# A change to a kernel

A Trainium2 kernel in raw Bass. Each change is traced through the code before it is run; then its result is given, and at the end why.

## The inputs

From the reference program:

~~~python
D_MODEL = 1024
BATCH = 1
SEQ = 512
DEPTH = 1
N_HEADS = 8
HEAD_DIM = 64
V_DIM = 2 * HEAD_DIM
ROPE_THETA = 10000.0
Q_BLOCK = 128
SSM_GROUP = 16
SSM_GROUPS = 32
SSM_WIDTH = SSM_GROUP * SSM_GROUPS
SSM_STATE = 64
DT_MIN = 0.001
DT_MAX = 0.1
D_FF = 2816
CONV_WIDTH = 3
EPS = 1e-6
QK_COLS = N_HEADS * 2 * HEAD_DIM
V_COLS = N_HEADS * V_DIM
GATE_COLS = 2 * D_MODEL
IN_COLS = 2 * QK_COLS + V_COLS + SSM_WIDTH + GATE_COLS
N_ATTN_HEADS = 8
ATTN_WIDTH = N_ATTN_HEADS * HEAD_DIM
DILATED_PATTERNS = ((128, 1), (512, 4), (2048, 16))
SPAN = 128
MAX_DILATION = 16
PAD_MULT = MAX_DILATION * SPAN
LRU_WIDTH = D_MODEL // 2
N_LRU_BLOCKS = 8
LRU_BLOCK = LRU_WIDTH // N_LRU_BLOCKS
CONV_WIDTH_2 = 4
LRU_C = 8.0
MIX_WIDTH = ATTN_WIDTH + LRU_WIDTH
IN_WIDTH = 3 * ATTN_WIDTH + 2 * LRU_WIDTH
D_FF_2 = 4 * D_MODEL
NORM_EPS = 1e-6
_drawn_inputs = setup_inputs
def setup_inputs(seed=0):
    out = dict(first_inputs(seed))
    for name, value in second_inputs(seed + 1).items():
        if name != "x":
            out[name + "_2"] = value
    return out
def setup_inputs(seed=0):
    import zlib
    import numpy as np
    out = dict(_drawn_inputs(seed))
    spreads = {}
    factors = {'q_norm_gain': 4.401,
     'k_norm_gain': 5.575,
     'lambda_q1': 64.0,
     'subln_gain': 3.762,
     'ssm_a_re': 64.0,
     'ssm_a_im': 32.296,
     'ssm_log_dt': 34.336,
     'ssm_b_re': 45.744,
     'ssm_b_im': 46.008,
     'ssm_c_re': 45.88,
     'ssm_c_im': 45.752,
     'b_glu': 49.986,
     'norm2_gain': 3.644,
     'conv_b': 3.052,
     'b_rgate_2': 64.0,
     'b_igate_2': 64.0,
     'mix_norm_pre_2': 7.285,
     'mix_norm_post_2': 8.0,
     'mlp_norm_pre_2': 8.0,
     'mlp_norm_post_2': 8.0,
     'conv_b_2': 8.0}
    for name, (base, spread) in spreads.items():
        noise = np.random.default_rng([zlib.crc32(name.encode()), seed]).standard_normal(out[name].shape)
        drawn = base * np.exp(spread * noise) if base else spread * noise
        out[name] = __import__('jax').numpy.asarray(drawn.astype(out[name].dtype))
    for name, factor in factors.items():
        out[name] = (out[name] * factor).astype(out[name].dtype)
    return out
~~~

## The kernel

This version passes the check below. Parts that the changes do not touch are left out, as marked.

~~~python
from contextlib import ExitStack
import concourse.bass as bass
from concourse import mybir
P = 128
T = 512
D = 1024
KT = D // P
HEADS = 8
QB = T // P
FF1 = 2816 // P
FF2 = 4096 // P
SSM_T = 512 // P
LANE_T = 2048 // P
# ... lines 14 to 16 left out
STEP = 8
NCH = T // STEP
GRP = 16
# ... lines 20 to 30 left out
SMALL = 221312
# ... lines 32 to 84 left out
for _n in UNITS:
# ... lines 86 to 92 left out
    TILES_AFTER.append(_o)
# ... lines 94 to 109 left out
def aux_order():
# ... lines 111 to 113 left out
    for h in range(HEADS + 2):
        g = h - 1
        if 0 <= g < HEADS:
            x.append(("vt", g))
            s += [("s", g, 0), ("s", g, 1)]
        if h >= 2:
            y.append(("pv", h - 2))
        if 0 <= g < HEADS:
            s += [("t", g, 0), ("t", g, 1)]
        if h < HEADS:
            x.append(("ssq_k", h))
        if h >= 2:
            y.append(("ssq_o", h - 2))
        if 0 <= g < HEADS:
            s += [("s", g, 2), ("s", g, 3)]
        if h < HEADS:
            x.append(("ssq_q", h))
# ... lines 131 to 133 left out
    for t in range(LRU_T):
        x.append(("rg", t))
        y.append(("ig", t))
    for j in range(PAIRS + 1):
        if j > 0:
            for i in (0, 2):
                s += [("p", j - 1, i), ("p", j - 1, i + 1), ("t2", j - 1, i), ("t2", j - 1, i + 1)]
            y.append(("pv2", j - 1))
        if j < PAIRS:
            x.append(("vt2", j))
# ... lines 144 to 148 left out
def build(nc, weights, x_dram, consts, rope, masks, params, ssm_b, ssm_c, lru_w, out):
    with ExitStack() as ctx:
        def sb(name, shape, dt=F32, scope=ctx):
            return scope.enter_context(nc.sbuf_tensor(name, shape, dt))
        def sem(name):
            return ctx.enter_context(nc.semaphore(name))
# ... lines 155 to 159 left out
        hid = sb("hid", [P, KT, T])
        with ExitStack() as s:
# ... lines 162 to 165 left out
        def small():
            at = SMALL
            for name, shape, dt, size in (("cst", [P, C_ROT], F32, 4 * C_ROT), ("msk", [P, N_MASK], BF16, 2 * N_MASK),
# ... lines 169 to 171 left out
                yield nc.alloc_sbuf_tensor_at(name, shape, dt, offset=at)
                at += -(-size // 32) * 32
        cst, msk, prm, lam_t, lcf, soft, blocks, gain_swapped, both = small()
        with ExitStack() as first:
            gates = sb("gates", [P, 16, T], scope=first)
            with ExitStack() as s:
                mix_lo_high = sb("mix_lo_high", [P, 4, T], F32R, scope=s)
            with ExitStack() as s:
                sq_lo = sb("sq_lo", [P, 3, T], F32R, scope=s)
            y5 = sb("y5", [P, SSM_T, T], scope=first)
            with ExitStack() as s:
                gt = sb("gt", [P, 2, LANE_T, STEP + 1, GRP], scope=s)
                toep = sb("toep", [P, 2 * LANE_T, P], scope=s)
                e_sb = sb("e_sb", [P, 2, LANE_T, P], scope=s)
                lane = sb("lane", [P, 24, LANE_T], scope=s)
                pw = sb("pw", [P, 2, STEP + 1, LANE_T], scope=s)
                m16 = sb("m16", [P, GRP], scope=s)
                skip = sb("skip", [P, SSM_T, GRP], scope=s)
            with ExitStack() as s:
                rtab = sb("rtab", [P, 2, T], scope=s)
                kq_raw = sb("kq_raw", [P, 2, T], scope=s)
                kq_rs = sb("kq_rs", [P, 3, T], scope=s)
                rope_a = sb("rope_a", [P, T], scope=s)
                kq_rot = sb("kq_rot", [P, 2, T], scope=s)
                kk = sb("kk", [P, 2, T], scope=s)
                qq = sb("qq", [P, 2, T], scope=s)
                v_raw = sb("v_raw", [P, T], scope=s)
                with ExitStack() as s2:
                    g_hi = sb("g_hi", [P, SSM_T, T], F32R, scope=s2)
                    g_lo = sb("g_lo", [P, SSM_T, T], F32R, scope=s2)
                    s_hi = sb("s_hi", [P, SSM_T, T], F32R, scope=s2)
                    s_lo = g_lo
                vv = sb("vv", [P, 2, QB, P], scope=s)
                pr = sb("pr", [P, 2, 2, T], scope=s)
# ... lines 206 to 211 stand in the diff
            act_hi = sb("act_hi", [P, 2, CHUNK, T], F32R, scope=s)
            act_lo = sb("act_lo", [P, 2, CHUNK, T], F32R, scope=s)
            cnv = sb("cnv", [P, 2, 2, T], scope=s)
            hsrc = sb("hsrc", [P, 2, T], scope=s)
            cu = sb("cu", [P, 2, T], scope=s)
        acc = sb("acc", [P, KT, T])
        with ExitStack() as s:
            mx2_hi = sb("mx2_hi", [P, KT, T], F32R, scope=s)
            mx2_lo = sb("mx2_lo", [P, KT, T], F32R, scope=s)
            xc = sb("xc", [P, LRU_T, T], scope=s)
            tt = sb("tt", [P, LRU_T, T], scope=s)
            lru_b = sb("lru_b", [P, 2, LRU_T, P], scope=s)
            kk2 = sb("kk2", [P, 2, T], scope=s)
            qq2 = sb("qq2", [P, 2, T], scope=s)
            v_raw2 = sb("v_raw2", [P, T], scope=s)
            vv2 = sb("vv2", [P, QB, P], scope=s)
            prob2 = sb("prob2", [P, 6, T], scope=s)
            soft2 = sb("soft2", [P, 2, 8], scope=s)
        ra, ii = acc[:, 0:4], acc[:, 4:8]
        pr2 = prob2[:, 0:4].rearrange("p (n c) t -> p n c t", c=2)
        pt2 = [a.rearrange("p c (b q) -> p c b q", q=P) for a in (prob2[:, 4:6], acc[:, 4:6])]
        with ExitStack() as s:
            act2_hi = sb("act2_hi", [P, 2, CHUNK, T], F32R, scope=s)
            act2_lo = sb("act2_lo", [P, 2, CHUNK, T], F32R, scope=s)
            rel = sb("rel", [P, T], scope=s)
            rstd_sq = sb("rstd_sq", [P, T], scope=s)
            nrm_t = sb("nrm_t", [P, T], scope=s)
        sq_sum = {n: rstd_sq if n == 5 else rstd for n in range(1, 7)}
        a5_hi, a5_lo = act2_lo[:, 1], act2_lo[:, 0]
        b_in = gates[:, 4:6, :].rearrange("p a t -> p (a t)").rearrange("p (s r m) -> p s r m", r=2, m=P)
        c_in = gates[:, 6:8, :]
        u_rows = pairs[:].rearrange("p a t -> p (a t)").rearrange("p (g c) -> p g c", c=NCH)
        mag_t = gates[:, 6:8, :].rearrange("p a t -> p (a t)").rearrange("p (n c) -> p n c", c=NCH)
        b_lane = hid[:, 4:6, :]
        c_eff = hid[:, 6, :].rearrange("p (r n c) -> p r n c", r=2, c=GRP)
        b_eff = hid[:, 7, :].rearrange("p (r n c) -> p r n c", r=2, c=GRP)
        turn_t = y5[:].rearrange("p a t -> p (a t)").rearrange("p (r n c) -> p r n c", r=2, c=NCH)
        e_lane = toep[:].rearrange("p (r n) m -> p r n m", r=2)
        gt_flat = gt[:].rearrange("p r n d c -> p (r n d c)")
        toep_flat = toep[:].rearrange("p g m -> p (g m)")
        e_flat = e_sb[:].rearrange("p r n m -> p (r n m)")
        vz = e_flat[:, 0:2 * LANE_T * NCH].rearrange("p (r n c) -> p r n c", r=2, c=NCH)
        v_m = e_flat[:, 2 * LANE_T * NCH:4 * LANE_T * NCH].rearrange("p (r n c) -> p r n c", r=2, c=NCH)
        y_tok = [a.rearrange("p (s m) -> p s m", s=STEP) for a in
                 (hid[:, 4:6, :].rearrange("p a t -> p (a t)"), hid[:, 6:8, :].rearrange("p a t -> p (a t)"))]
        states_t = turn_t
        kt = rstd[:].rearrange("p (s m) -> p s m", m=P)
        msk_raw = gates[:, 0:2, :].rearrange("p a t -> p (a t)")[:, 0:N_MASK]
        ones_first = gates[:, 2, 0:P]
        sq_first = gates[:, 8:16, :]
        sq_hi = [pairs_r[:, 2], pairs_r[:, 3], pairs_r[:, 0]]
        sq_full = nrm[:, 1]
        u_dram = nc.dram_tensor("u_dram", (2 * LANE_T, GRP, STEP, NCH), F32).ap()
        k_dram = nc.dram_tensor("k_dram", (2 * LANE_T, GRP, P), F32).ap()
        o_last = pairs_r[:, 2]
        o_slots = [0, 1, 2, 3, 4, 5, 7, 8, 9, 14, 10, 11, 12, 13, 6, None]
        def o_half(h, low):
            slot = o_slots[2 * h + low]
            return o_last if slot is None else o_split[:, slot]
        def mix_lo(m):
            return mix_lo_low[:, m] if m < 4 else mix_lo_high[:, m - 4]
        def mix(m):
            return gates[:, 8 + m]
        def psum(name, shape):
            return ctx.enter_context(nc.psum_tensor(name, shape, F32))
        pg = [psum(f"pg{b}", [P, T]) for b in range(2)]
        px, py = psum("px", [P, T]), psum("py", [P, T])
        ps = [psum(f"ps{b}", [P, 2, T]) for b in range(2)]
        w_landed = [sem(f"w_landed{s}") for s in range(RING)]
        hi_done = sem("hi_done")
        lo_in = [sem(f"lo_in{s}") for s in range(RING)]
        tile_done = sem("tile_done")
        pg_free = [sem(f"pg_free{b}") for b in range(2)]
        px_full, px_free = sem("px_full"), sem("px_free")
        py_full, py_free = sem("py_full"), sem("py_free")
        ps_full, ps_free = sem("ps_full"), [sem(f"ps_free{b}") for b in range(2)]
        src_done, xhi_done, xlo_done = sem("src_done"), sem("xhi_done"), sem("xlo_done")
        x_landed = [sem(f"x_landed{n}") for n in range(4)]
        m_landed = sem("m_landed")
        c_landed, p_landed, s_landed, r_landed, l_landed, x2_landed = (
            sem(n) for n in ("c_landed", "p_landed", "s_landed", "r_landed", "l_landed", "x2_landed"))
        stored = sem("stored")
        sum_high, sum_low = sem("sum_high"), sem("sum_low")
# ... lines 295 to 302 stand in the diff
        sums_low, blocks_made = [sem("k_low"), sem("q_low"), sem("o_low")], sem("blocks_made")
        gelu_done, gate_done = sem("gelu_done"), sem("gate_done")
        act_c, dve_c = sem("act_c"), sem("dve_c")
        roped, maxed, combed, o_sq, o_done = (sem(n) for n in ("roped", "maxed", "combed", "o_sq", "o_done"))
        rs_k, rs_q, rs_o = sem("rs_k"), sem("rs_q"), sem("rs_o")
        cnv_act, silu_done, res_done = sem("cnv_act"), sem("silu_done"), sem("res_done")
        fin_mul, fin_pe, fin_act, fin_pool, fin_done = (sem(n) for n in ("fin_mul", "fin_pe", "fin_act", "fin_pool", "fin_done"))
        half_sum, half_ln = sem("half_sum"), sem("half_ln")
        xc_act, xc_done, la_done, tt_dve, tt_act, lru_h = (sem(n) for n in ("xc_act", "xc_done", "la_done", "tt_dve", "tt_act", "lru_h"))
        pv2_hi, cnv_done, gelu2_done, acc_done = sem("pv2_hi"), sem("cnv_done"), sem("gelu2_done"), sem("acc_done")
        ident = cst[:, C_ID:C_ID + P]
        ones = cst[:, C_ONES:C_ONES + P]
        block_ones = cst[:, C_BLK:C_BLK + P]
        mult = cst[:, C_MULT:C_MULT + T]
        ident_b = msk[:, M_ID:M_ID + P]
        def par(name, i=0):
            a, w = PARAMS[name]
            return prm[:, a + i:a + i + 1]
        def pars(name):
            a, w = PARAMS[name]
            return prm[:, a:a + w]
        def cc(i):
            return cst[:, i:i + 1]
        def lows(u):
# ... lines 327 to 338 left out
        halves = [slice(0, HALF), slice(HALF, T)]
# ... lines 340 to 345 left out
        def _(sp):
            for n in range(4):
                sp.dma_start(hid[:, 2 * n:2 * n + 2], x_dram[:, 2 * n:2 * n + 2]).then_inc(x_landed[n], 16)
# ... lines 349 to 368 left out
            for t in range(SSM_T):
                evacuated(sp, ("u", t))
                sp.dma_start(u_dram.rearrange("g i s c -> (g i) (s c)")[P * t:P * t + P], hid[:, t]).then_inc(u_out, 16)
# ... lines 372 to 374 left out
            for r in range(STEP):
                sp.dma_start(u_rows[GRP * r:GRP * r + GRP], u_dram[:, :, STEP - 1 - r, :].rearrange("g i c -> i g c"))\
# ... lines 377 to 379 left out
            sp.wait_ge(kt_made, 1)
            sp.dma_start(k_dram.rearrange("(s j) i m -> (j i) s m", j=STEP), kt).then_inc(k_out, 16)
            sp.wait_ge(toep_zero, 1)
            sp.wait_ge(k_out, 16)
            for r in range(STEP):
                sp.dma_start(toep[GRP * r:GRP * r + GRP, :, GRP * (STEP - 1 - r):P],
                             k_dram[:, :, 0:GRP * (r + 1)].rearrange("g i m -> i g m")).then_inc(k_in, 16)
# ... lines 387 to 412 left out
            for half, cols in enumerate(halves):
                for k in FIN_ORDER:
# ... lines 415 to 420 left out
                    sp.dma_start(out[:, k, cols], hid[:, k, cols]).then_inc(stored, 16)
            sp.wait_ge(stored, 16 * 2 * KT)
        @block.gpsimd
        def _(pool):
# ... lines 425 to 431 left out
            pool.memset(toep[:], 0.0).then_inc(toep_zero, 1)
            for v in range(11, len(UNITS)):
                lo(v, v % RING)
            for half, cols in enumerate(halves):
                for k in range(ON_PE, ON_PE + ON_POOL):
                    pool.wait_ge(fin_mul, KT * half + FIN_ORDER.index(k) + 1)
                    pool.tensor_tensor(hid[:, k, cols], hid[:, k, cols], acc[:, k, cols], ALU.add).then_inc(fin_pool, 1)
        @block.tensor
        def _(pe):
# ... lines 441 to 533 left out
            def into_turns(half):
                for r in range(2):
                    bank = flat(s_use((("er", half), r)))
                    pe.wait_ge(e_made, r + 1)
                    for n in range(LANE_T // 2):
                        last = pe.transpose(bank[:, P * n:P * n + P], e_lane[:, r, LANE_T // 2 * half + n, :], ident)
                    last.then_inc(ps_full, 1)
            def chunk_inputs():
                ps_read(pe, (("er", 1), 0))
                ps_read(pe, (("er", 1), 1))
                pe.wait_ge(u_in, 16 * STEP)
                for r in range(2):
                    bank = flat(s_use(("e", r)))
                    for n in range(LANE_T):
                        for h in range(2):
                            last = pe.matmul(bank[64 * h:64 * h + 64, NCH * n:NCH * n + NCH],
                                             e_sb[:, r, n, 64 * h:64 * h + 64], u_rows[:, 2 * n + h, :], start=True, stop=True)
                    last.then_inc(ps_full, 1)
            def kernels():
                x_use("kt")
                pe.wait_ge(g_made, 1)
                for t in range(SSM_T):
                    for r in range(2):
                        for q in range(4):
                            n = 4 * t + q
                            last = pe.matmul(px[32 * q:32 * q + 32, P * t:P * t + P], b_lane[:, r, 32 * n:32 * n + 32],
                                             gt[:, r, n, 0:STEP, :].rearrange("p d c -> p (d c)"), start=r == 0, stop=r == 1)
                last.then_inc(px_full, 1)
# ... lines 562 to 580 stand in the diff
                ps_read(pe, ("y", half))
                for step in range(STEP):
                    last = pe.transpose(flat(bank)[:, P * step:P * step + P], y_tok[half][:, step, :], ident)
                last.then_inc(ps_full, 1)
            behind = {2: [lambda: into_turns(0)], 3: [lambda: into_turns(1)], 4: [kernels], 5: [chunk_inputs],
                      10: [lambda: chunk_outputs(0), lambda: chunk_outputs(1)],
                      11: [lambda: output_turns(0), lambda: output_turns(1)]}
            first_pair()
            input_turns()
            for t in range(2, SSM_T):
                named(("u", t), XH, XL)
            for n, g in enumerate(GATES_FIRST):
                named(("gate", g), XH, XL)
                for step in behind.get(n, ()):
                    step()
            def scores(h, i):
                bank, w = s_use(("s", h, i)), P * (i + 1)
                pe.wait_ge(roped, 2 * h + 2)
                for c in range(2):
                    r = slice(64 * c, 64 * c + 64)
                    pe.matmul(bank[:, c, 0:w], qq[r, h % 2, P * i:P * i + P], kk[r, h % 2, 0:w], start=True, stop=False)
                for c in range(2):
                    last = pe.matmul(bank[:, c, P * i:w], ident_b, msk[:, M_TRI:M_TRI + P], start=False, stop=True)
                last.then_inc(ps_full, 1)
# ... lines 605 to 723 left out
            def last_sum(half, part):
                cols = halves[half]
                if part == 0:
# ... lines 727 to 731 left out
                    pe.matmul(sum_bank[half][:, cols], ones, sq_sum[6][:, cols], start=True, stop=False)
                else:
                    pe.wait_ge(sq_done, KT * 5 + KT + half)
                    pe.matmul(sum_bank[half][:, cols], ones, sqr[:, (KT - 1) % 2, cols], start=False, stop=True)                        .then_inc(half_sum, 1)
            def last_unit(name):
# ... lines 737 to 739 left out
                for half, cols in enumerate(halves):
                    bank = last_bank[half]
                    for k in range(KT):
# ... lines 743 to 745 left out
                        xh, xl = act2_hi[:, 1, k, cols], act2_lo[:, 1, k, cols]
                        pe.matmul(bank[:, cols], wh, xh, start=k == 0, stop=False)
                        pe.matmul(bank[:, cols], wh, xl, start=False, stop=False)
                        last = pe.matmul(bank[:, cols], wl, xh, start=False, stop=k == KT - 1)
# ... lines 750 to 782 left out
            def scores2(j, i):
                bank, w = s_use(("p", j, i)), P * (i + 1)
                for c in range(2):
                    r = slice(64 * c, 64 * c + 64)
# ... lines 787 to 797 left out
            def values2(j, i):
# ... lines 799 to 801 left out
                for b in range(i + 1):
                    for c in range(2):
                        r = slice(64 * c, 64 * c + 64)
# ... lines 805 to 861 left out
            def residual(k, half):
# ... lines 863 to 868 left out
                pe.matmul(fin_banks[half][k][:, halves[half]], ident, hid[:, k, halves[half]], start=True, stop=False)
# ... lines 870 to 886 left out
        def _(act):
            sent = {}
            def put(ins, s):
                ins.then_inc(s, 1)
                sent[s.name] = sent.get(s.name, 0) + 1
                return sent[s.name]
            def hi(u):
# ... lines 894 to 899 left out
                act.activation(w_hi[:, s], w_raw[:, s], ACT.Copy)
                put(act.activation(w_lo[:, s], w_raw[:, s], ACT.Copy, scale=-1.0), hi_done)
# ... lines 902 to 912 left out
            def split_hi(group, k, dst, src):
                act.wait_ge(src_done, SRC[group] + k + 1)
                put(act.activation(dst, src, ACT.Copy), xhi_done)
# ... lines 916 to 921 left out
            def high_of_sum(n):
                act.wait_ge(sq_read, adds_until(n + 1))
                put(act.activation(pairs_r[:, 2], sq_sum[n][:], ACT.Copy), sum_high)
# ... lines 925 to 934 left out
            for k in range(KT):
                act.wait_ge(x_landed[k // 2], 16)
                put(act.activation(sq_first[:, k], hid[:, k], ACT.Square), sq_done)
# ... lines 938 to 940 left out
            put(act.activation(w_hi[:, 0], w_raw[:, 0], ACT.Copy), hi_done)
# ... lines 942 to 944 left out
            put(act.activation(w_hi[:, 1], w_raw[:, 1], ACT.Copy), hi_second)
# ... lines 946 to 948 left out
            for k in range(KT):
                split_hi("norm1", k, x_hi[:, k], nrm[:, k % 2])
                if k in (0, 2, 4):
                    u = k // 2 + 1
                    put(act.activation(w_lo[:, u], w_raw[:, u], ACT.Copy, scale=-1.0), hi_done)
                if k in (1, 3):
                    u = k // 2 + 2
                    act.wait_ge(w_landed[u], 16)
                    act.activation(w_hi[:, u], w_raw[:, u], ACT.Copy)
# ... lines 958 to 965 left out
            for t in range(SSM_T):
                if t > 0:
                    ahead(("u", t))
                a = done(("u", t))
                free(act.activation(hid[:, t].rearrange("p (s c) -> p s c", c=NCH), a.rearrange("p (c s) -> p s c", s=STEP),
                                    ACT.Copy), ("u", t))
                if t == 1:
                    for r in range(2):
                        act.activation(b_lane[:, r], ps_ready(act, ("bt", r))[:, 0, :], ACT.Copy)\
                            .then_inc(ps_free[SUSE[("bt", r)] % 2], 1)
            act.activation(blocks[:, 0], ones, ACT.Copy)
            act.activation(blocks[:, 1], block_ones, ACT.Copy).then_inc(blocks_made, 1)
            def gate(g):
                ahead(("gate", g))
                free(act.activation(gates[:, g], done(("gate", g)), ACT.Sigmoid), ("gate", g))
            for n, g in enumerate(GATES_FIRST):
                gate(g)
                if n in (2, 3):
                    for r in range(2):
                        use = (("er", n - 2), r)
                        act.activation(e_sb[:, r, LANE_T // 2 * (n - 2):LANE_T // 2 * (n - 1), :].rearrange("p n m -> p (n m)"),
                                       ps_ready(act, use)[:].rearrange("p a t -> p (a t)"), ACT.Copy)\
                            .then_inc(ps_free[SUSE[use] % 2], 1)
# ... lines 989 to 994 stand in the diff
                        bank = ps_ready(act, use)
                        for h in range(2):
                            ins = act.activation(y_tok[half].rearrange("p s (w h c) -> p h w s c", h=2, c=GRP)[:, h],
                                                 bank[:, h, :].rearrange("p (w s c) -> p w s c", s=STEP, c=GRP), ACT.Copy)
                        ins.then_inc(ps_free[SUSE[use] % 2], 1)
                if n == 11:
                    for half in range(2):
                        use = ("yt", half)
                        bank = ps_ready(act, use)
                        for t in range(2):
                            ins = act.activation(y5[:, 2 * half + t].rearrange("p (c s) -> p s c", s=STEP),
                                                 bank[:].rearrange("p a t -> p (a t)").rearrange("p (s a c) -> p a s c", s=STEP, c=NCH)[:, t],
                                                 ACT.Gelu_apprx_tanh)
                        ins.then_inc(ps_free[SUSE[use] % 2], 1)
            ps_read(act, ("yt", 0))
            ps_read(act, ("yt", 1))
            for t in range(SSM_T):
                put(act.activation(g_hi[:, t], y5[:, t], ACT.Copy), xhi_done)
            act.dma_start(rtab[:], rope).then_inc(r_landed, 16)
            def exps(use, dst, w, i, negmax, sums):
                act.wait_ge(maxed, EXPS[use] + 1)
                bank = ps_ready(act, use)
                for c in range(2):
# ... lines 1018 to 1024 left out
            def turned(h, i):
                w = P * (i + 1)
                bank = ps_ready(act, ("t", h, i))
                act.activation(pt[:, 0:i + 1, P * i:w], bank[:, 0, 0:w].rearrange("p (j q) -> p j q", q=P), ACT.Copy)\
                    .then_inc(ps_free[SUSE[("t", h, i)] % 2], 1)
            def kq_out(h, name, n, gain):
# ... lines 1031 to 1034 left out
                free(act.activation(kq_raw[:, n], a, ACT.Copy), (name, h))
# ... lines 1036 to 1045 left out
            def glu(m):
# ... lines 1047 to 1049 left out
                free(act.activation(hid[:, m], a, ACT.Sigmoid, bias=par("b_glu", m)), ("glu", m))
            def late_gate(g):
                free(act.activation(gates[:, g], done(("gate", g)), ACT.Copy), ("gate", g))
# ... lines 1053 to 1055 left out
            free(act.activation(v_raw[:], done(("v", 0)), ACT.Copy), ("v", 0))
# ... lines 1057 to 1068 left out
            def o_high(h):
# ... lines 1070 to 1072 left out
                put(act.activation(o_half(h, 0), hid[:, h], ACT.Copy), xhi_done)
            for h in range(1, HEADS + 2):
# ... lines 1075 to 1079 left out
                if attends:
                    px_ready(("vt", g))
                    act.activation(vv[:, g % 2], px[:].rearrange("p (j d) -> p j d", d=P), ACT.Copy).then_inc(px_free, 1)
# ... lines 1083 to 1093 left out
                if h >= 2:
                    py_ready(("pv", h - 2))
                    put(act.activation(sq_hi[2] if h <= HEADS else nrm[:, 0], py[:], ACT.Square), o_sq)
                    act.activation(hid[:, h - 2], py[:], ACT.Copy).then_inc(py_free, 1)
# ... lines 1098 to 1116 left out
                if h < HEADS:
                    ahead(("v", h))
                    free(act.activation(v_raw[:], done(("v", h)), ACT.Copy), ("v", h))
# ... lines 1120 to 1126 left out
            for g in GATES_LAST:
                evacuated(act, ("gate", g))
                act.activation(gates[:, g], gates[:, g], ACT.Sigmoid).then_inc(gate_done, 1)
            for m in range(KT):
                ahead(("attn", m))
                if m >= 2:
                    if m == 2:
                        act.wait_ge(xlo_done, SPLIT["o"] + KT)
                    act.dma_start(hid[:, m - 2], x_dram[:, m - 2]).then_inc(x2_landed, 16)
                split_hi("mix", m, mix_hi[:, m], mix(m))
                if m >= KT - 2:
                    act.dma_start(hid[:, m], x_dram[:, m]).then_inc(x2_landed, 16)
            ln_and_exp()
            for m in range(KT):
                ahead(("out", m))
                evacuated(act, ("out", m))
                square(2, m, hid[:, m])
# ... lines 1144 to 1148 left out
            for kind, c in order:
# ... lines 1150 to 1169 left out
                else:
                    if (kind, c) == order[-1]:
                        ln_and_exp()
                    for m in range(KT):
                        ahead(("down", c, m))
                        if (kind, c) == order[-1]:
                            evacuated(act, ("down", c, m))
                            square(3, m, hid[:, m])
# ... lines 1178 to 1194 left out
            def turned2(j, i):
                w = P * (i + 1)
                bank = ps_ready(act, ("t2", j, i))
                act.activation(pt2[i % 2][:, :, 0:i + 1, :], bank[:, :, 0:w].rearrange("p c (b q) -> p c b q", q=P), ACT.Copy)\
# ... lines 1199 to 1204 left out
            def values2(j):
                px_ready(("vt2", j))
                act.activation(vv2[:], px[:].rearrange("p (b d) -> p b d", d=P), ACT.Copy).then_inc(px_free, 1)
            for j in range(PAIRS + 1):
# ... lines 1209 to 1241 left out
                if g >= 0:
                    py_ready(("pv2", g))
                    put(act.activation(mx2_hi[:, g], py[:], ACT.Copy), pv2_hi)
# ... lines 1245 to 1249 left out
            for m in range(KT):
                ahead(("out2", m))
                put(act.activation(x_hi[:, m], hid[:, m], ACT.Copy, scale=par("mlp_pre", m)), xhi_done)
                a = done(("out2", m))
                square(4, m, a)
                put(act.activation(a5_hi[:, m], a, ACT.Copy, scale=both[:, m:m + 1]), xhi_done)
                free(act.activation(acc[:, m], a, ACT.Copy), ("out2", m))
# ... lines 1257 to 1259 left out
            for k in range(KT):
                act.wait_ge(res_done, k + 1)
                put(act.activation(x_hi[:, k], hid[:, k], ACT.Copy, scale=par("mlp_pre", k)), xhi_done)
            order = ffn_order(FF2)
            for kind, c in order:
                a, b = chunks_of(FF2)[c]
                if kind == "up":
                    if c >= 2:
                        act.wait_ge(tile_done, TILE[("down2", c - 2, KT - 1)] + 1)
                    for i in range(a, b):
# ... lines 1270 to 1276 left out
                        if 0 <= i - 2 < KT:
                            square(5, i - 2, hid[:, i - 2])
# ... lines 1279 to 1282 left out
                else:
                    if (kind, c) == order[-1]:
                        ln_and_exp()
                    for m in range(KT):
                        ahead(("down2", c, m))
                        if c == 0:
                            free(act.activation(acc[:, m], done(("down2", c, m)), ACT.Copy), ("down2", c, m))
# ... lines 1290 to 1292 left out
            for half, cols in enumerate(halves):
                act.wait_ge(acc_done, half + 1)
                act.wait_ge(sq_read, adds_until(6) + KT - 3)
                put(act.activation(sqr[:, (KT - 1) % 2, cols], acc[:, KT - 1, cols], ACT.Square), sq_done)
                act.wait_ge(half_sum, half + 1)
                act.activation(rstd[:, cols], sum_bank[half][:, cols], ACT.Ln, bias=cc(C_EPS), scale=1.0 / D).then_inc(half_ln, 1)
                act.wait_ge(half_ln, half + 1)
                put(act.activation(sum_bank[half][:, cols], rstd[:, cols], ACT.Exp, scale=-0.5), rstd_ready)
            for half, cols in enumerate(halves):
                for k in range(ON_PE):
                    act.wait_ge(fin_pe, ON_PE * half + k + 1)
                    act.activation(hid[:, k, cols], fin_banks[half][k][:, cols], ACT.Copy).then_inc(fin_act, 1)
        @block.vector
        def _(dve):
            sent = {}
            def put(ins, s):
                ins.then_inc(s, 1)
                sent[s.name] = sent.get(s.name, 0) + 1
                dve.wait_ge(s, sent[s.name])
# ... lines 1312 to 1319 left out
            def tt_(out_, a, b, op=ALU.mult):
                return dve.tensor_tensor(out_, a, b, op)
# ... lines 1322 to 1325 left out
            def split_lo(n, dst, src, hi_):
                dve.wait_ge(xhi_done, n + 1)
                put(tt_(dst, src, hi_.bitcast(F32), ALU.subtract), xlo_done)
# ... lines 1329 to 1334 left out
            def low_of_sum(n):
                dve.wait_ge(sum_high, SPLIT_SUMS.index(n) + 1)
                put(tt_(pairs_r[:, 3], sq_sum[n][:], pairs_r[:, 2].bitcast(F32), ALU.subtract), sum_low)
            def scaled(group, m, gain, n, last=KT - 1):
                put(ts(nrm[:, m % 2], hid[:, m], par(gain, m), ALU.mult), src_done)
                for k in ([m - 1] if m > 0 else []) + ([m] if m == last else []):
                    if k == last:
                        low_of_sum(n)
                    split_lo(SPLIT[group] + k, x_lo[:, k], nrm[:, k % 2], x_hi[:, k])
# ... lines 1344 to 1361 left out
            link(ts(L(L_N), L(L_N), BIG, ALU.subtract))
# ... lines 1363 to 1367 left out
            dve.tensor_tensor(w_lo[:, 0], w_raw[:, 0], w_hi[:, 0].bitcast(F32), ALU.subtract).then_inc(lo_first, 1)
            root_ready(1)
            for k in range(KT + 1):
                if k < KT:
                    put(stt(nrm[:, k % 2], hid[:, k], par("norm1", k), rstd[:]), src_done)
# ... lines 1373 to 1401 left out
            link(tt_(L(L_T1), L(L_T1), L(L_T2), ALU.subtract))
# ... lines 1403 to 1408 left out
            def square_of(c, n, qc, qn):
# ... lines 1410 to 1412 left out
                tt_(L(qc), L(qc), L(L_T3), ALU.subtract)
# ... lines 1414 to 1419 left out
            for n in (1, 2, 4):
                def top(i):
                    return pw[:, i, n:n + 1, :].broadcast_to([P, n, LANE_T])
                low_re, low_im = pw[:, 0, 1:n + 1], pw[:, 1, 1:n + 1]
                t0 = gt_flat[:, 0:n * LANE_T].rearrange("p (d n) -> p d n", n=LANE_T)
                t1 = gt_flat[:, P:P + n * LANE_T].rearrange("p (d n) -> p d n", n=LANE_T)
# ... lines 1426 to 1429 left out
                tt_(pw[:, 0, n + 1:2 * n + 1], pw[:, 0, n + 1:2 * n + 1], t0, ALU.subtract)
                link(tt_(pw[:, 1, n + 1:2 * n + 1], pw[:, 1, n + 1:2 * n + 1], t1, ALU.add))
            def powers(i, d):
                return pw[:, i, 0:d].rearrange("p d (n o) -> p n d o", o=1).broadcast_to([P, LANE_T, d, GRP])
            def spread(a, d):
                return a.rearrange("p n (o c) -> p n o c", o=1).broadcast_to([P, LANE_T, d, GRP])
            def narrow(wide):
                return wide.rearrange("p r (n h c) -> p r n h c", h=2, c=GRP)
# ... lines 1438 to 1443 left out
            e_re, e_im = (e_lane[:, r].rearrange("p n (d c) -> p n d c", c=GRP) for r in range(2))
            e_t = gt_flat[:, 0:LANE_T * P].rearrange("p (n d c) -> p n d c", n=LANE_T, c=GRP)
            put(times(e_re, e_t, powers(0, STEP), spread(b_eff[:, 0], STEP), powers(1, STEP), spread(b_eff[:, 1], STEP),
                      ALU.subtract), e_made)
            put(times(e_im, e_t, powers(0, STEP), spread(b_eff[:, 1], STEP), powers(1, STEP), spread(b_eff[:, 0], STEP),
                      ALU.add), e_made)
            c_wide = narrow(c_in)
            c_raw = gt_flat[:, 0:T].rearrange("p (r n c) -> p r n c", r=2, c=GRP)
            c_t = gt_flat[:, T:2 * T].rearrange("p (r n c) -> p r n c", r=2, c=GRP)
            def scalar(i):
                return lane[:, i, :].rearrange("p (n o) -> p n o", o=1).broadcast_to([P, LANE_T, GRP])
# ... lines 1455 to 1461 left out
            tt_(c_eff[:, 0], c_eff[:, 0], c_t[:, 0], ALU.subtract)
            link(stt(c_eff[:, 1], c_eff[:, 1], -1.0, c_t[:, 1], ALU.mult, ALU.subtract))
            for half in range(2):
                lanes_of = slice(LANE_T // 2 * half, LANE_T // 2 * (half + 1))
                g_re, g_im = gt[:, 0, lanes_of], gt[:, 1, lanes_of]
                g_t = y5[:].rearrange("p a t -> p (a t)")[:, 0:LANE_T // 2 * (STEP + 1) * GRP]\
                    .rearrange("p (n d c) -> p n d c", d=STEP + 1, c=GRP)
                w_re, w_im = (powers(r, STEP + 1)[:, lanes_of] for r in range(2))
                c_re, c_im = (spread(c_eff[:, r], STEP + 1)[:, lanes_of] for r in range(2))
                link(times(g_re, g_t, w_re, c_re, w_im, c_im, ALU.add))
                last = times(g_im, g_t, w_re, c_im, w_im, c_re, ALU.subtract)
                if half == 0:
                    link(last)
                else:
                    put(last, g_made)
# ... lines 1477 to 1483 left out
            for k in range(6):
                n = 1 << k
                def at_n(i):
                    return lane[:, i, :].rearrange("p (t o) -> p t o", o=1).broadcast_to([P, LANE_T, n])
                old_c, old_s = turn_t[:, 0, :, 0:n], turn_t[:, 1, :, 0:n]
                new_c, new_s = turn_t[:, 0, :, n:2 * n], turn_t[:, 1, :, n:2 * n]
                t0 = gates[:, 4, 0:LANE_T * n].rearrange("p (t n) -> p t n", n=n)
                t1 = gates[:, 5, 0:LANE_T * n].rearrange("p (t n) -> p t n", n=n)
# ... lines 1492 to 1495 left out
                tt_(new_c, new_c, t0, ALU.subtract)
# ... lines 1497 to 1500 left out
                if k == 3:
                    link(dve.tensor_reduce(m16[:], ident.rearrange("p (j c) -> p c j", c=GRP), AX.X, ALU.add))
                    link(tt_(skip[:], m16[:].rearrange("p (o c) -> p o c", o=1).broadcast_to([P, SSM_T, GRP]),
                             pars("ssm_d").rearrange("p (s o) -> p s o", o=1).broadcast_to([P, SSM_T, GRP])))
                    px_read(dve, "kt")
                    put(tt_(kt[:, :, 0:GRP], kt[:, :, 0:GRP], skip[:], ALU.add), kt_made)
            link(tt_(L(L_M8), L(L_MAG), L(L_MAG)))
            link(tt_(L(L_M8), L(L_M8), L(L_M8)))
            link(tt_(L(L_M8), L(L_M8), L(L_M8)))
            link(dve.tensor_copy(mag_t, lane[:, L_M8, :].rearrange("p (n o) -> p n o", o=1).broadcast_to([P, LANE_T, NCH])))
            link(dve.memset(mag_t[:, :, 0:1], 0.0))
            def lanes(bank):
                return bank[:].rearrange("p a t -> p (a t)").rearrange("p (n c) -> p n c", c=NCH)
            co, si = turn_t[:, 0], turn_t[:, 1]
            ps_ready(dve, ("e", 1))
            in_re, in_im = (lanes(ps_ready(dve, ("e", r))) for r in range(2))
            tt_(vz[:, 0], in_re, co)
            tt_(v_m[:, 1], in_re, si).then_inc(ps_free[0], 1)
            tt_(vz[:, 1], in_im, co)
            tt_(v_m[:, 0], in_im, si).then_inc(ps_free[1], 1)
            ps_read(dve, ("e", 0))
            ps_read(dve, ("e", 1))
            tt_(vz[:, 0], vz[:, 0], v_m[:, 0], ALU.add)
            link(tt_(vz[:, 1], vz[:, 1], v_m[:, 1], ALU.subtract))
            for r in range(2):
                flow = vz[:, r].rearrange("p n c -> p (n c)")
                last = dve.tensor_tensor_scan(flow, mag_t.rearrange("p n c -> p (n c)"), flow, 0.0, ALU.mult, ALU.add)
            put(last, scanned)
            tt_(v_m[:, 0], vz[:, 0], co)
            link(tt_(v_m[:, 1], vz[:, 1], co))
            tt_(vz[:, 0], vz[:, 0], si)
# ... lines 1532 to 1539 stand in the diff
            link(ts(lam_t[:, 6:7], par("subln"), 1.0 - LAM_INIT, ALU.mult))
            dve.wait_ge(lane_act, 4)
            link(ts(lcf[:, 2], lcf[:, 1], 2.0, ALU.add))
            link(dve.reciprocal(lcf[:, 2], lcf[:, 2]))
            link(tt_(lcf[:, 2], lcf[:, 2], lcf[:, 1]))
            link(tt_(lcf[:, 3], lcf[:, 2], lcf[:, 2]))
            link(ts(lcf[:, 4], lcf[:, 3], 1.0 / 17, ALU.mult))
            for n in (15, 13, 11, 9, 7, 5, 3):
                link(stt(lcf[:, 4], lcf[:, 4], 1.0 / n, lcf[:, 3], ALU.add, ALU.mult))
            link(stt(lcf[:, 4], lcf[:, 4], 1.0, lcf[:, 2], ALU.add, ALU.mult))
            link(ts(lcf[:, 5], pars("lru"), -1.0, ALU.mult, 0.0, ALU.max))
            link(stt(lcf[:, 5], lcf[:, 4], 2.0, lcf[:, 5], ALU.mult, ALU.add))
            link(ts(lcf[:, 6], lcf[:, 5], 8.0, ALU.mult))
            link(ts(lcf[:, 7], lcf[:, 5], -8.0, ALU.mult))
            for t in range(SSM_T):
                split_lo(SPLIT["g"] + t, g_lo[:, t], y5[:, t], g_hi[:, t])
            for m in range(SSM_T):
                evacuated(dve, ("glu", m))
                put(tt_(y5[:, m], y5[:, m], hid[:, m]), src_done)
            for m in range(SSM_T):
                split_lo(SPLIT["s"] + m, s_lo[:, m], y5[:, m], s_hi[:, m])
            def maximum(use, w, i, s):
                bank = ps_ready(dve, use)
                put(dve.tensor_reduce(s[:, i % 2, 0:2], bank[:, :, 0:w], AX.X, ALU.max, negate=True), maxed)
# ... lines 1564 to 1579 left out
            def o_low(h):
                split_lo(SPLIT["o"] + h, o_half(h, 1), hid[:, h], o_half(h, 0))
            def sums_rest(h, n, src):
                link(tt_(sq_full, src, src))
                put(tt_(sq_lo[:, n], sq_full, sq_hi[n].bitcast(F32), ALU.subtract), sums_low[n])
# ... lines 1585 to 1587 left out
            def o_rest(h):
                py_read(dve, ("pv", h))
                sums_rest(h, 2, hid[:, h])
# ... lines 1591 to 1598 left out
            def ssm_out(n):
                for m in (2 * n, 2 * n + 1):
                    free(tt_(mix(m), done(("ssm", m)), gates[:, 8 + m]), ("ssm", m))
# ... lines 1602 to 1612 left out
            for h in range(1, HEADS + 2):
# ... lines 1614 to 1637 left out
                if h >= 2:
                    py_read(dve, ("pv", h - 2))
                    dve.wait_ge(rs_o, h - 1)
                    put(stt(hid[:, h - 2], hid[:, h - 2], lam_t[:, 6:7], kq_rs[:, 2]), o_done)
# ... lines 1642 to 1655 left out
            for m in range(KT + 1):
                if m < KT:
                    if m in GATES_LAST:
                        dve.wait_ge(gate_done, m - GATES_LAST[0] + 1)
                    free(tt_(nrm[:, m % 2], done(("attn", m)), gates[:, m]), ("attn", m))
# ... lines 1661 to 1665 left out
            for m in range(KT):
                free(tt_(hid[:, m], hid[:, m], done(("out", m)), ALU.add), ("out", m))
# ... lines 1668 to 1681 left out
            for kind, c in order:
# ... lines 1683 to 1699 left out
                else:
                    for m in range(KT):
                        if c > 0:
                            evacuated(dve, ("down", c - 1, m))
                        free(tt_(hid[:, m], hid[:, m], done(("down", c, m)), ALU.add), ("down", c, m))
# ... lines 1705 to 1754 left out
            for j in range(1, PAIRS + 1):
# ... lines 1756 to 1789 left out
                if g >= 0:
                    dve.wait_ge(pv2_hi, g + 1)
                    tt_(mx2_lo[:, g], py[:], mx2_hi[:, g].bitcast(F32), ALU.subtract).then_inc(py_free, 1)
                    py_read(dve, ("pv2", g))
            def gained_lo(n, dst, src, gain, hi_):
                dve.wait_ge(xhi_done, n + 1)
                put(stt(dst, src, gain, hi_.bitcast(F32), ALU.mult, ALU.subtract), xlo_done)
            for m in range(KT):
                gained_lo(SPLIT["early"] + 2 * m, x_lo[:, m], hid[:, m], par("mlp_pre", m), x_hi[:, m])
# ... lines 1799 to 1806 left out
            def norm4_lo(k):
                gained_lo(SPLIT["norm4"] + k, x_lo[:, k], hid[:, k], par("mlp_pre", k), x_hi[:, k])
            for m in range(KT):
                link(stt(nrm_t[:], acc[:, m], par("mix_post", m), rstd[:]))
                put(tt_(hid[:, m], hid[:, m], nrm_t[:], ALU.add), res_done)
# ... lines 1812 to 1850 left out
            def last_tile(half):
                name, cols = ("down2", 3, KT - 1), halves[half]
                dve.wait_ge(tile_done, TILE[name] + 1 + half)
                put(tt_(acc[:, KT - 1, cols], acc[:, KT - 1, cols], last_bank[half][:, cols], ALU.add), acc_done)
            last_tile(0)
            for half, cols in enumerate(halves):
                root_ready(6 + half)
                for n, k in enumerate(FIN_ORDER):
                    put(stt(acc[:, k, cols], acc[:, k, cols], par("mlp_post", k), sum_bank[half][:, cols]), fin_mul)
                    if (half, n) == (0, 0):
                        last_tile(1)
                put(tt_(hid[:, KT - 1, cols], hid[:, KT - 1, cols], acc[:, KT - 1, cols], ALU.add), fin_done)
# ... lines 1863 to 1911 left out
def _parameters(i):
    import numpy as np
    def cols(a):
        return np.asarray(a).reshape(-1, P).T
    def lanes(a):
        return np.asarray(a).reshape(LANE_T, P).T
# ... lines 1918 to 1920 left out
    parts = {
        "norm1": cols(i["norm1_gain"][0]), "norm2": cols(i["norm2_gain"][0]),
        "mix_pre": cols(i["mix_norm_pre_2"][0]), "mix_post": cols(i["mix_norm_post_2"][0]),
        "mlp_pre": cols(i["mlp_norm_pre_2"][0]), "mlp_post": cols(i["mlp_norm_post_2"][0]),
        "qg": cols(np.tile(i["q_norm_gain"][0], 2)), "kg": cols(np.tile(i["k_norm_gain"][0], 2)),
        "subln": cols(i["subln_gain"][0]), "lam": lam,
        "cw": np.concatenate([cols(i["conv_w"][0][j]) for j in range(3)], axis=1), "cb": cols(i["conv_b"][0]),
        "b_glu": cols(i["b_glu"][0]), "ssm_d": cols(i["ssm_d"][0]),
        "a_re": lanes(i["ssm_a_re"][0]), "a_im": lanes(i["ssm_a_im"][0]),
        "log_dt": lanes(np.repeat(i["ssm_log_dt"][0], 64)),
        "cw2": np.concatenate([cols(i["conv_w_2"][0][j]) for j in range(4)], axis=1), "cb2": cols(i["conv_b_2"][0]),
        "b_r": cols(i["b_rgate_2"][0]), "b_i": cols(i["b_igate_2"][0]), "lru": cols(i["lru_lambda_2"][0]),
# ... lines 1933 to 1937 left out
    c = np.zeros((P, 2, LANE_T, 32), np.float32)
# ... lines 1939 to 1948 left out
    return out, b, c.reshape(P, 2, LANE_T * 32), lru
def kernel(**inputs):
# ... lines 1951 to 1961 left out
    args = [nc.dram_tensor(n, a.shape, mybir.dt.from_np(a.dtype), kind="ExternalInput").ap() for n, a in arrays.items()]
    args.append(nc.dram_tensor("out", (P, KT, T), F32, kind="ExternalOutput").ap())
# ... lines 1964 to 1966 left out
~~~

## The check

Each version is built for the chip and then run in the instruction-level simulator with its race detector on. The run must end, and the outputs must be finite and agree with the reference within bounds. A version can fail by a data race, a semaphore race, a deadlock, NaN or inf, wrong values, a read of memory that it has not written, or a refusal by the build. The simulator fills memory that was never written with NaN and refuses most reads of bytes that still belong to an earlier tile.

## Change 1, to the kernel above

~~~diff
--- before.py
+++ after.py
@@ -206,6 +206,8 @@
                 pa = sb("pa", [P, 2, T], scope=s)
                 pt = sb("pt", [P, QB, T], scope=s)
             o_split = sb("o_split", [P, 15, T], F32R, scope=first)
+            with ExitStack() as s:
+                gs = sb("gs", [P, 2, LANE_T, P], scope=s)
             mix_hi = sb("mix_hi", [P, KT, T], F32R, scope=first)
             mix_lo_low = sb("mix_lo_low", [P, 4, T], F32R, scope=first)
         with ExitStack() as s:
@@ -295,8 +297,8 @@
         sq_done, sq_read, rstd_ready = sem("sq_done"), sem("sq_read"), sem("rstd_ready")
         both_made, h5_read = sem("both_made"), sem("h5_read")
         lane_act, lane_dve, lam_dve = sem("lane_act"), sem("lane_dve"), sem("lam_dve")
-        e_made, g_made, scanned, states, toep_zero, kt_made = (
-            sem(n) for n in ("e_made", "g_made", "scanned", "states", "toep_zero", "kt_made"))
+        e_made, g_made, scanned, states, stacked, toep_zero, kt_made = (
+            sem(n) for n in ("e_made", "g_made", "scanned", "states", "stacked", "toep_zero", "kt_made"))
         u_out, u_in, k_out, k_in = (sem(n) for n in ("u_out", "u_in", "k_out", "k_in"))
         swapped = [sem("swapped_k"), sem("swapped_q")]
         ones_made, lo_first, hi_second = sem("ones_made"), sem("lo_first"), sem("hi_second")
@@ -562,19 +564,17 @@
             def chunk_outputs(half):
                 bank = flat(s_use(("y", half)))
                 pe.wait_ge(states, 1)
+                pe.wait_ge(stacked, 4)
                 pe.wait_ge(k_in, 16 * STEP)
                 for w in range(4):
                     group = []
                     for h, side in ((0, 0), (1, 1), (1, 0), (0, 1)):
                         m = 4 * (2 * half + side) + 2 * (w // 2) + w % 2
-                        group.append((slice(64 * side, 64 * side + 64), slice(64 * h, 64 * h + 64), m, 2 * m + h, T * h + P * w))
-                    for cols, rows, m, g, at in group:
+                        group.append((slice(64 * side, 64 * side + 64), h, m, 2 * m + h, T * h + P * w))
+                    for cols, h, m, g, at in group:
                         pe.matmul(bank[cols, at:at + P], u_rows[:, g, :], toep[:, g, :], start=True, stop=False)
-                    for r in range(2):
-                        for cols, rows, m, g, at in group:
-                            last = pe.matmul(bank[cols, at:at + P], states_t[rows, r, m, :],
-                                             gt[rows, r, m, 1:STEP + 1, :].rearrange("p d c -> p (d c)"),
-                                             start=False, stop=r == 1)
+                    for cols, h, m, g, at in group:
+                        last = pe.matmul(bank[cols, at:at + P], states_t[:, h, m, :], gs[:, h, m, :], start=False, stop=True)
                 last.then_inc(ps_full, 1)
             def output_turns(half):
                 bank = s_use(("yt", half))
@@ -989,6 +989,11 @@
                 if n == 4:
                     px_ready("kt")
                     act.activation(rstd[:], px[:], ACT.Copy).then_inc(px_free, 1)
+                if 5 <= n < 9:
+                    h, r = divmod(n - 5, 2)
+                    act.wait_ge(g_made, 1)
+                    act.activation(gs[64 * r:64 * r + 64, h].rearrange("p n (d c) -> p n d c", c=GRP),
+                                   gt[64 * h:64 * h + 64, r, :, 1:STEP + 1, :], ACT.Copy).then_inc(stacked, 1)
                 if n == 10:
                     for half in range(2):
                         use = ("y", half)
@@ -1532,8 +1537,11 @@
             link(tt_(vz[:, 1], vz[:, 1], si))
             dve.memset(states_t[:, 0, :, 0:1], 0.0)
             link(dve.memset(states_t[:, 1, :, 0:1], 0.0))
-            tt_(states_t[:, 0, :, 1:NCH], v_m[:, 0, :, 0:NCH - 1], vz[:, 1, :, 0:NCH - 1], ALU.subtract)
-            put(tt_(states_t[:, 1, :, 1:NCH], v_m[:, 1, :, 0:NCH - 1], vz[:, 0, :, 0:NCH - 1], ALU.add), states)
+            for h in range(2):
+                lane_rows = slice(64 * h, 64 * h + 64)
+                tt_(states_t[0:64, h, :, 1:NCH], v_m[lane_rows, 0, :, 0:NCH - 1], vz[lane_rows, 1, :, 0:NCH - 1], ALU.subtract)
+                last = tt_(states_t[64:P, h, :, 1:NCH], v_m[lane_rows, 1, :, 0:NCH - 1], vz[lane_rows, 0, :, 0:NCH - 1], ALU.add)
+            put(last, states)
             px_read(dve, "lam")
             link(tt_(lam_t[:, 4:5], lam_t[:, 3:4], lam_t[:, 2:3], ALU.subtract))
             link(ts(lam_t[:, 5:6], lam_t[:, 4:5], -LAM_INIT, ALU.add))
~~~

### Trace

1. The diff, hunk by hunk.
   - SBUF: `gs`, [P, 2, LANE_T, P] fp32, is allocated in a scope that closes at once, between `o_split` and `mix_hi`.
   - Semaphore: `stacked` is added.
   - PE, `chunk_outputs`: adds a wait `stacked` >= 4. Two 64-row matmuls per group become one 128-row matmul on `states_t[:, h, m, :]` and `gs[:, h, m, :]`.
   - ACT, gates n = 5..8: four copies from `gt` into `gs`, each incrementing `stacked`.
   - DVE: the last two subtract/add instructions become four, writing `states_t` with r on the partition half and h on the middle axis.

2. Arithmetic of the new layout. For n = 5, 6, 7, 8, `divmod(n - 5, 2)` gives (h, r) = (0,0), (0,1), (1,0), (1,1). Each copy puts `gt[64h.., r]` at `gs[64r.., h]`. DVE puts the real part of rows 64h at `states_t[0:64, h]` and the imaginary part at `states_t[64:P, h]`. One contraction over 128 rows then equals the old sum over r of 64-row contractions. All four (h, r) pairs are covered, and h and m index both operands alike. The algebra is right.

3. PSUM accumulation. For each w, the group is (0,0), (1,1), (1,0), (0,1) in (h, side). h picks the bank through `T * h + P * w`, and side picks the quadrant pair. No two open groups share a bank and quadrant, so a `start=True` clears no partial sum of another open group. The next w starts only after `stop=True` matmuls were issued, and PE matmuls run in program order according to the Trainium skill's TensorE page. The output slice is 64 columns of the array by 128 moving columns, within a bank. No fault here.

4. DVE operands. `v_m[lane_rows, ...]` and `vz[lane_rows, ...]` start in the same quadrant (0 or 64), and the output starts at 0 or 64. Both inputs share a quadrant, so the two-SBUF-input hazard does not arise. `states_t` is `turn_t`, whose `co` and `si` reads precede on DVE, with a `link` on the memset in between. Column 0 is still zeroed on all partitions of both middle indices. `put(last, states)` still increments once.

5. Could `stacked` deadlock? ACT needs `g_made` at n = 5, which DVE gives before the scan. PE already waits for `g_made` in `kernels` behind gate 4. The four increments come in ACT's n = 5..8, while PE waits behind gate 10. ACT needs nothing from `chunk_outputs` before n = 10. The count reaches exactly 4, so no hang.

6. Where does `gs` lie? Let B be the first byte after `y5`. The SSM scope opens there, and its sizes per partition are:
   - `gt`: 2*16*9*16*4 = 18432, so [B, B+18432).
   - `toep`: 32*128*4 = 16384, so [B+18432, B+34816).
   - `e_sb`: 2*16*128*4 = 16384, so [B+34816, B+51200).
   - `lane`, `pw`, `m16`, `skip`: from B+51200 to B+54208.

   That scope is closed, so the attention scope begins again at B, and after it `o_split` too. `o_split` is 15*2048 = 30720 bytes, [B, B+30720). `gs` is 2*16*128*4 = 16384 bytes, [B+30720, B+47104).

7. Does the allocator really reuse B for `o_split`? The attention scope first gives `rtab` 4096, `kq_raw` 4096, `kq_rs` 6144, `rope_a` 2048, `kq_rot` 4096, `kk` 4096, `qq` 4096, `v_raw` 2048: 30720 for these eight, exactly 15 slots. Slot 6 would be `kq_rs[:, 2]`, and `o_slots` keeps slot 6 for the last head. The permuted slot list fits an overlay on these buffers. The scopes are written as a stack and nothing printed pads between them.

8. So `gs` overlaps buffers of the SSM phase itself. [B+30720, B+34816) is the last 4096 bytes of `toep`, groups 24 to 31 of 32. [B+34816, B+47104) is the first 12288 bytes of `e_sb`, which is `e_flat[:, 0:3072]`. In `e_flat`, `vz` is elements 0 to 2047 and `v_m` is 2048 to 4095. All of `vz` and half of `v_m` therefore lie under `gs`.

9. Are those bytes dead when ACT writes at n = 5..8? The ACT copy waits only for `act.wait_ge(g_made, 1)`, plus what `gate(g)` at n = 5 needs. On PE, `chunk_inputs` is issued behind gate 5 and reads `e_sb[:, r, n, ...]` for r = 0, 1 and n = 0..15. ACT's `done(("gate", g))` at n = 5 is satisfied by the gate's own matmuls, which precede `chunk_inputs`. Nothing printed makes the copy for h = 0, r = 0, [B+30720, B+38912) on rows 0..63, wait for those reads. It covers `toep` groups 24..31 and `e_sb[:, 0, 0:8]`.

10. The same bytes have further live users.
    - SP fills `toep` by the eight `k_in` DMAs, after `kt_made` and `k_out`. ACT never waits on `k_in` before n = 9, so the DMA writes and the `gs` copies have no order.
    - DVE writes `vz` and `v_m` after PE's `("e", r)` results, scans `vz` in place, and reads both for `states_t`. The ACT copies at n = 6..8 wait on none of `scanned` or `states`.
    - `chunk_outputs` reads `toep[:, g, :]` for g up to 31 and also `gs` at those bytes, so both cannot hold their values at once.

11. Could an unseen ACT wait order all this? Lines inside `ahead` and `done` are left out. Even full ordering would leave step 10's last point: `toep` groups 24 to 31 and `gs[:, 0, 0:8]` share bytes and are both read by the same matmul loop.

12. Later reuse: `mix_hi` starts at the same byte as `gs` and is written after attention. ACT has by then passed `ps_ready` for `("y", half)`, which follows the `gs` reads. That side is closed.

13. Ranking. The contents are wrong on any schedule, but the unordered ACT write against PE's `e_sb` reads, the `k_in` DMAs and DVE's `vz` work comes earlier, and the race detector looks for exactly that. A read of bytes that belong to another tensor would be the fallback report. The forecast is a data race on the bytes that `gs` shares with `toep` and `e_sb`.

Verdict before the run: it fails with a data race (chance of passing: 4 in 100).

### Result

The version failed with a data race.

~~~text
RaceCondition: Single-core race (core 0)
WRITE(gs) without proper synchronization with prior op READ(e_sb) which is PE instruction #319, but this WRITE is only synchronized with PE instructions through #318.
Prior Instruction I-1211 :  PE Matmult wait:S[ps_free0]>=3 out=[dt.float32@ps0_set:[[1024, 64], [1, 64]]] in=[dt.float32@pairs_set:[[2048, 128], [1, 64]], dt.float32@e_sb_set:[[4096, 128], [1, 64]]] start_tensor_calc=True stop_tensor_calc=True tile_size=(128, 64) tile_position=(0, 0) 
Current Instruction I-8232 : ACT Activation wait:S[g_made]>=1 out=[dt.float32@gs_set:[[4096, 64], [1, 2048]]] in=[dt.float32@gt_set+16:[[4608, 64], [144, 16], [1, 128]], 0, 1, 0] func=ActivationFunctionType.Copy  update:S[stacked]++1
~~~

## Trying a fix

Step 9 found it: ACT's I-8232, the h = 0, r = 0 copy into `gs`, waits only for `g_made` and is ordered through PE #318; the `e_sb` read I-1211 is #319. Step 10's shared `toep` bytes need new placement: `e_sb`, dead once `states` fires.

~~~diff
--- before.py
+++ after.py
@@ -207,6 +207,5 @@
                 pt = sb("pt", [P, QB, T], scope=s)
             o_split = sb("o_split", [P, 15, T], F32R, scope=first)
-            with ExitStack() as s:
-                gs = sb("gs", [P, 2, LANE_T, P], scope=s)
+            gs = e_sb
             mix_hi = sb("mix_hi", [P, KT, T], F32R, scope=first)
             mix_lo_low = sb("mix_lo_low", [P, 4, T], F32R, scope=first)
@@ -990,7 +989,7 @@
                     px_ready("kt")
                     act.activation(rstd[:], px[:], ACT.Copy).then_inc(px_free, 1)
-                if 5 <= n < 9:
-                    h, r = divmod(n - 5, 2)
-                    act.wait_ge(g_made, 1)
+                if 6 <= n < 10:
+                    h, r = divmod(n - 6, 2)
+                    act.wait_ge(states, 1)
                     act.activation(gs[64 * r:64 * r + 64, h].rearrange("p n (d c) -> p n d c", c=GRP),
                                    gt[64 * h:64 * h + 64, r, :, 1:STEP + 1, :], ACT.Copy).then_inc(stacked, 1)
~~~

`e_sb` has the same 16384 bytes and shape, clear of `toep` and `gt`. `states` follows PE's `e_sb` reads and DVE's last `vz` and `v_m` reads, so all four copies are ordered. Gate 6 follows `chunk_inputs` on PE, and `stacked` still reaches 4 before ACT's gate 10, so a deadlock is unlikely. No space is added. Left-out waits and later reuse of these bytes are the remaining risk. Chance of passing: 88 in 100.

The patched version passed the check.

The run confirms that the patched version passes, with the copies in `e_sb` after `states`; it was not run on a chip. The patch cures the fault and keeps the 128-row contraction. It gives up the copies' chance to overlap DVE's scan, since they need `g_made` alone for their data. The move from gates 5 to 8 to gates 6 to 9 was not tested apart from the new wait, so its need is not proven.

## Why change 1 failed

Reused bytes need an order from their last use, read or write, to the new write, and two values needed at once cannot share bytes. The rule comes from the code and the message. Before the change there was no `gs`: PE read `gt` in place, and DVE wrote over `e_sb` only after `ps_ready` on the `("e", r)` results.

A chip is harmed too: unsynchronised access to one memory is a real hazard per the Trainium skill's architecture page, and the shared `toep` bytes would stay wrong (not run).

The trace in hindsight. Steps 6, 8 and 9 decided it, and they hold. Recounted: `lane`, `pw`, `m16` and `skip` add 3008 to reach 54208, the eight attention buffers listed in step 7 add to 30720, and the overlap holds 8 `toep` groups and 3072 `e_sb` elements.

Step 7 inferred the address reuse from the scopes; the reported overlap of `gs` and `e_sb` supports it. Step 11 left open whether `ahead` or `done` order the copy; the message settles that they do not for this pair.

Step 10's further conflicts, with the `k_in` DMAs, with `vz` and with `toep`, were not reported. The patched version has none of them: `e_sb` begins where `toep` ends, and the copies wait for `states`.

To carry over. When a change places a buffer on space that other buffers use before or after it, add up its byte range against all of them. For each overlap, find what orders the earlier buffer's last read or write before the later buffer's first write, and check that both are not needed at once.
